# A change to a kernel

A Trainium2 kernel in Tile. Each change is traced through the code before it is run; then its result is given, and at the end why.

## The inputs

From the reference program:

~~~python
D_MODEL = 1024
BATCH = 1
SEQ = 512
DEPTH = 2
RET_HEAD_DIM = 128
RET_WIDTH = D_MODEL // 2
RET_HEADS = RET_WIDTH // RET_HEAD_DIM
HGRN_HEAD_DIM = 128
HGRN_WIDTH = D_MODEL - RET_WIDTH
HGRN_HEADS = HGRN_WIDTH // HGRN_HEAD_DIM
MIX_WIDTH = RET_WIDTH + HGRN_WIDTH
IN_WIDTHS = [RET_WIDTH] * 4 + [HGRN_WIDTH] * 5
IN_COLS = sum(IN_WIDTHS)
RET_CHUNK = 128
HGRN_CHUNK = 64
ROPE_BASE = 10000.0
N_EXPERTS = 16
CAPACITY_FACTOR = 2
EXPERT_FF = 1024
NORM_EPS = 1e-6
kernel_name = "hymba_style_retention_hgrn2_expert_choice_encoder"
_drawn_inputs = setup_inputs
def setup_inputs(seed: int = 0) -> dict:
    key = jax.random.key(seed)
    ks = jax.random.split(key, 14)
    f32 = jnp.float32
    x = jax.random.normal(ks[0], (BATCH, SEQ, D_MODEL), f32)
    norm1_g = 1.0 + 0.02 * jax.random.normal(ks[1], (DEPTH, D_MODEL), f32)
    w_in = jax.random.normal(ks[2], (DEPTH, D_MODEL, IN_COLS), f32) * D_MODEL ** -0.5
    ret_norm_g = 1.0 + 0.02 * jax.random.normal(ks[3], (DEPTH, RET_WIDTH), f32)
    hgrn_norm_g = 1.0 + 0.02 * jax.random.normal(ks[4], (DEPTH, HGRN_WIDTH), f32)
    w_out = jax.random.normal(ks[5], (DEPTH, MIX_WIDTH, D_MODEL), f32) * MIX_WIDTH ** -0.5
    lower_bounds = 0.1 * jax.random.normal(ks[6], (DEPTH, HGRN_WIDTH), f32)
    norm2_g = 1.0 + 0.02 * jax.random.normal(ks[7], (DEPTH, D_MODEL), f32)
    w_router = jax.random.normal(ks[8], (DEPTH, D_MODEL, N_EXPERTS), f32) * D_MODEL ** -0.5
    w_gate = jax.random.normal(ks[9], (DEPTH, N_EXPERTS, D_MODEL, EXPERT_FF), f32) * D_MODEL ** -0.5
    w_up = jax.random.normal(ks[10], (DEPTH, N_EXPERTS, D_MODEL, EXPERT_FF), f32) * D_MODEL ** -0.5
    w_down = jax.random.normal(ks[11], (DEPTH, N_EXPERTS, EXPERT_FF, D_MODEL), f32) * EXPERT_FF ** -0.5
    final_norm_g = 1.0 + 0.02 * jax.random.normal(ks[12], (D_MODEL,), f32)
    return {"x": x, "norm1_g": norm1_g, "w_in": w_in, "ret_norm_g": ret_norm_g,
            "hgrn_norm_g": hgrn_norm_g, "w_out": w_out, "lower_bounds": lower_bounds,
            "norm2_g": norm2_g, "w_router": w_router, "w_gate": w_gate, "w_up": w_up,
            "w_down": w_down, "final_norm_g": final_norm_g}
def setup_inputs(seed=0):
    import zlib
    import numpy as np
    out = dict(_drawn_inputs(seed))
    spreads = {}
    factors = {'ret_norm_g': 8.966,
     'hgrn_norm_g': 8.664,
     'lower_bounds': 7.022,
     'final_norm_g': 8.324,
     'norm2_g': 4.857}
    for name, (base, spread) in spreads.items():
        noise = np.random.default_rng([zlib.crc32(name.encode()), seed]).standard_normal(out[name].shape)
        drawn = base * np.exp(spread * noise) if base else spread * noise
        out[name] = __import__('jax').numpy.asarray(drawn.astype(out[name].dtype))
    for name, factor in factors.items():
        out[name] = (out[name] * factor).astype(out[name].dtype)
    return out
~~~

## The kernel

This version passes the check below. Parts that the changes do not touch are left out, as marked.

~~~python
from collections import deque
from contextlib import ExitStack
import numpy as np
import concourse.bass as bass
import concourse.tile as tile
from concourse import mybir
F32 = mybir.dt.float32
F32R = mybir.dt.float32r
BF = mybir.dt.bfloat16
U8 = mybir.dt.uint8
AF = mybir.ActivationFunctionType
OP = mybir.AluOpType
P = 128
S = 512
D = 1024
NT = S // P
ND = D // P
NH = 4
DEPTH = 2
NE = 16
CAP = 64
EPS = 1e-6
LEVELS = (2, 4, 8, 16, 32, 64)
N_SLOTS = 22
PIECES = ((0, 512), (512, 256), (768, 256))
# ... lines 26 to 56 left out
class Kernel:
    def __init__(self, ctx, tc, a, out, depth=DEPTH, dump=None):
        self.tc, self.nc, self.a, self.out = tc, tc.nc, a, out
        self.depth, self.dump = depth, dump or {}
        pool = lambda name, bufs, **k: ctx.enter_context(tc.tile_pool(name=name, bufs=bufs, **k))
# ... lines 62 to 64 left out
        self.t4 = pool("t4", 6)
# ... lines 66 to 74 left out
    def slot(self, shape, dt=F32):
        if not self.free:
            raise MemoryError(f"no slot: {[t.name for _, t in self.owner.values()]} {list(self.loaded)}")
        i = self.free.popleft()
        self.n += 1
        t = self.sp.tile([P] + list(shape), dt, tag=f"s{i}", name=f"s{i}_{self.n}")
        self.owner[id(t)] = (i, t)
        return t
    def put(self, *tiles):
        for t in tiles:
            i, _ = self.owner.pop(id(t))
            self.free.append(i)
    def tmp2(self, dt=F32, shape=(512,)):
        self.n += 1
        return self.t2.tile([P] + list(shape), dt, tag="t2", name=f"t2_{self.n}")
    def tmp4(self, shape=(1024,), dt=F32):
        self.n += 1
        return self.t4.tile([P] + list(shape), dt, tag="t4", name=f"t4_{self.n}")
    def small(self, shape, dt=F32, tag=None, bufs=None):
        self.n += 1
        tag = tag or "sm" + "x".join(map(str, shape))
        return self.sm.tile([P] + list(shape), dt, tag=tag, name=f"sm_{self.n}", bufs=bufs)
    def pj(self):
        self.n += 1
        return self.ps.tile([P, 512], F32, tag="pj", name=f"pj_{self.n}", bufs=4)
    def pb(self):
        self.n += 1
        return self.ps.tile([P, 512], F32, tag="pb", name=f"pb_{self.n}", bufs=4)
# ... lines 103 to 139 left out
    def pump(self, until=None, ahead=99, kinds=None):
        while self.wq:
            if until is None:
                if not self.free or self.early() >= self.EARLY or kinds and self.wq[0][0][0] not in kinds or \
                        sum(1 for k in self.loaded if not kinds or k[0] in kinds) >= ahead:
                    return
            key = self.wq[0][0]
            self.load(*self.wq.popleft())
            if key == until:
                return
    def load(self, key, src, shape):
        t = self.slot(shape)
        for i, part in enumerate(src if isinstance(src, list) else [src]):
            dst = t[:, i] if isinstance(src, list) else t
            self.nc.sync.dma_start(dst if len(part.shape) > 2 or isinstance(src, list) else dst.rearrange("p k c -> p (k c)"), part)
        self.loaded[key] = t
    def early(self):
        return sum(1 for k in self.loaded if k[1] > self.layer)
    def take(self, key):
        if key not in self.loaded:
            self.pump(until=key)
        return self.loaded.pop(key)
    def consts(self):
        nc, a, cp = self.nc, self.a, self.cp
        self.rows = self.tmp2(shape=(P,))[:16]
        nc.sync.dma_start(self.rows, a["norm1_g"].rearrange("l (h p) -> (l h) p", p=P))
        self.ident = cp.tile([P, P], F32, name="ident")
        nc.sync.dma_start(self.ident, a["ident"])
        self.eps = cp.tile([P, 1], F32, name="eps")
        nc.vector.memset(self.eps, EPS)
        self.root()
        self.pick = cp.tile([P, 2, NH + 32], F32, name="pick")
        nc.vector.memset(self.pick, 0.0)
        for i, x in enumerate((1.0, 0.25)):
            nc.vector.memset(self.pick[:, i, NH:NH + 1], x)
    def norm_gain(self):
        nc = self.nc
        pt = self.pb()
        nc.tensor.transpose(pt[:, :16], self.rows, self.ident[:16, :16])
        self.cols1 = self.cp.tile([P, 16], F32, name="cols1")
        nc.vector.tensor_copy(self.cols1, pt[:, :16])
    def const_rows(self):
        self.rows = self.tmp2(shape=(P,))[:24]
        for i, nm in enumerate(("ret_norm_g", "hgrn_norm_g", "lower_bounds")):
            self.nc.sync.dma_start(self.rows[8 * i:8 * i + 8], self.a[nm].rearrange("l (h p) -> (l h) p", p=P))
        self.rows2 = self.tmp2(shape=(2 * P,))[:8]
        self.nc.sync.dma_start(self.rows2, self.a["norm2_g"].rearrange("l (j p) -> (l j) p", p=2 * P))
    def more_consts(self):
        nc, a, cp = self.nc, self.a, self.cp
        q = nc.gpsimd
        pt = self.pb()
        nc.tensor.transpose(pt[:, :24], self.rows, self.ident[:24, :24])
        for i in range(2):
            nc.tensor.transpose(pt[:, 24 + 8 * i:32 + 8 * i], self.rows2[:, self.apart(0, i)], self.ident[:8, :8])
        self.cols = cp.tile([P, 40], F32, name="cols")
        nc.vector.tensor_copy(self.cols[:, :24], pt[:, :24])
        nc.vector.tensor_copy(self.cols[:, 24:].rearrange("p (j two) -> p two j", two=2),
                              pt[:, 24:40].rearrange("p (two j) -> p two j", two=2))
        self.lmask = cp.tile([P, len(LEVELS), P], U8, name="lmask")
        lm = self.tmp4([len(LEVELS), P])
        q.dma_start(lm, a["lmask"])
        nc.gpsimd.tensor_copy(self.lmask, lm)
        for nm, shape in (("slots", [CAP]), ("sel", [NH + 1 + NT]), ("two", [P]), ("fold", [NE]), ("dec_k", [NH, 2])):
            t = cp.tile([P] + shape, F32, name=nm)
            setattr(self, nm, t)
            q.dma_start(t, a[nm])
        turns = self.tmp2(shape=(P + 2,))
        nc.gpsimd.memset(turns, 0.0)
        nc.gpsimd.memset(self.view(turns, 1, [[2, P // 2 + 1]]), 1.0)
        self.parity = cp.tile([P, P + 2], F32R, name="parity")
        nc.gpsimd.tensor_copy(self.parity, turns)
        self.selR = cp.tile([P, NH + 1], F32R, name="selR")
        nc.gpsimd.tensor_copy(self.selR, self.sel[:, :NH + 1])
        u = self.tmp2(shape=(P,))
        q.dma_start(u, a["upto"])
        self.upto, self.all = cp.tile([P, P], BF, name="upto"), cp.tile([P, P], BF, name="all")
        nc.gpsimd.tensor_copy(self.upto, u)
        nc.gpsimd.memset(self.all, 1.0)
        self.lower_bound()
    def lower_bound(self):
        nc, cp = self.nc, self.cp
        lb = cp.tile([P, 8, 4], F32, name="lbwork")
        l0, l1 = self.cols[:, 16:20], self.cols[:, 20:24]
        v = nc.vector
        v.tensor_tensor(lb[:, 0], l0, l1, op=OP.max)
        v.tensor_tensor(lb[:, 1], l0, lb[:, 0], op=OP.subtract)
        v.tensor_tensor(lb[:, 2], l1, lb[:, 0], op=OP.subtract)
        nc.scalar.activation(lb[:, 1:3], lb[:, 1:3], AF.Exp)
        v.tensor_tensor(lb[:, 3], lb[:, 1], lb[:, 2], op=OP.add)
# ... lines 229 to 231 left out
        v.tensor_tensor(lb[:, 5], lb[:, 1], lb[:, 2], op=OP.add)
        v.tensor_tensor(lb[:, 6], lb[:, 5], lb[:, 1], op=OP.subtract)
        v.tensor_scalar(lb[:, 7], lb[:, 6], -1.0, 1.0, op0=OP.mult, op1=OP.add)
        self.lb, self.omlb = lb[:, 6], lb[:, 7]
    @staticmethod
    def apart(lo, k):
        at = lo + k // 2 * 2 * P + k % 2
        return slice(at, at + 2 * P - 1, 2)
    def view(self, t, off, dims):
        return bass.AP(tensor=t.tensor, offset=t.offset + off, ap=[list(t.ap[0])] + [list(d) for d in dims])
    def squares(self, tt, part, lo, n, engine):
        nc = self.nc
        hv, s = self.h[tt // 2][:, tt % 2, lo:lo + n], self.ss[:, part, tt:tt + 1]
        junk = self.tmp2(BF)[:, :n]
        if engine is nc.scalar:
            nc.scalar.activation(junk, hv, AF.Square, accum_out=s)
        else:
            nc.vector.scalar_tensor_tensor(junk, hv, 1.0, hv, op0=OP.mult, op1=OP.mult, accum_out=s)
    def new_squares(self):
        self.ss = self.small([3, NT], tag="ss", bufs=2)
    def root(self):
        self.nc.scalar.activation(self.small([1], tag="root", bufs=1), self.eps, AF.Sqrt)
    def idle(self, n):
        pt, x = self.pb(), self.picked[0][0].rearrange("p t c -> p (t c)")
        for _ in range(n):
            self.nc.tensor.matmul(pt, lhsT=x[:, :P], rhs=x[:, :512], start=True, stop=True)
    def rstd(self, a, b):
        r = self.small([NT], tag="r")[:, a:b]
        for _ in self.rstd_steps(a, b, r):
            pass
        return r
    def rstd_steps(self, a, b, out):
        nc, v = self.nc, self.nc.vector
        w = self.small([3, NT], tag="rstd")[:, :, a:b]
        v.scalar_tensor_tensor(w[:, 0], self.ss[:, 0, a:b], D * EPS, self.ss[:, 1, a:b], op0=OP.add, op1=OP.add)
        nc.scalar.activation(w[:, 1], w[:, 0], AF.Sqrt, scale=1.0 / D)
        yield
        v.reciprocal(w[:, 1], w[:, 1])
        v.tensor_tensor(w[:, 2], w[:, 1], w[:, 1], op=OP.mult)
        v.scalar_tensor_tensor(w[:, 2], w[:, 2], -0.5 / D, w[:, 0], op0=OP.mult, op1=OP.mult)
        v.scalar_tensor_tensor(out, w[:, 2], 1.5, w[:, 1], op0=OP.add, op1=OP.mult)
    def load_h(self, src):
        self.h = [self.slot([2, D]) for _ in range(2)]
        for tt in range(NT):
            self.nc.sync.dma_start(self.h[tt // 2][:, tt % 2], src[:, tt])
    def begin(self, l):
        self.mix_layer, self.nsplit, self.parts, self.wo = l, 0, {}, {}
        self.turned = {}
    def turn_in(self, ks, banks):
        for tt in range(NT):
            for k, pt in zip(ks, banks):
                self.nc.tensor.transpose(pt[:, tt * P:(tt + 1) * P], self.h[tt // 2][:, tt % 2, k * P:(k + 1) * P],
                                         self.ident)
        self.turned.update(zip(ks, banks))
    def gain1(self, k):
        return self.cols1[:, 8 * self.mix_layer + k:8 * self.mix_layer + k + 1]
    def evacuate_turned(self, k, x, engine):
        if engine is self.nc.scalar:
            engine.activation(x, self.turned[k], AF.Copy, scale=self.gain1(k))
        else:
            engine.tensor_scalar(x, self.turned[k], self.gain1(k), None, op0=OP.mult)
        self.turned[k] = (x,)
    def norm1(self, l):
        nc, v = self.nc, self.nc.vector
        if l == 0:
            self.begin(0)
            self.new_squares()
            self.norm_gain()
            banks = [self.pj() for _ in range(4)] + [self.pb() for _ in range(4)]
            self.turn_in(range(ND), banks)
            for tt in range(NT):
                self.squares(tt, 0, 0, 512, nc.scalar)
                self.squares(tt, 1, 512, 512, v)
        r = self.rstd(0, NT)
        if l > 0:
            self.evacuate_turned(6, self.xg[:, 2], v)
            for t in self.h:
                nc.gpsimd.dma_start(self.hd[:, 2 * self.h.index(t):2 * self.h.index(t) + 2], t)
        self.put(*self.h)
        if l > 0:
            self.split(0)
        self.evacuate_turned(0, self.tmp2(), nc.scalar)
        if l == 0:
            self.split(0)
        pr = self.pj()
        for tt in range(NT):
            nc.tensor.matmul(pr[:, tt * P:(tt + 1) * P], lhsT=r[:, tt:tt + 1].to_broadcast([P, P]), rhs=self.ident,
                             start=True, stop=True)
        rb = self.tmp2()
# ... lines 321 to 323 left out
        for k in range(ND):
            H, L = self.xH[k // 4][:, k % 4], self.xL[k // 4][:, k % 4]
            t = self.turned.pop(k)
            if k % 2 == 0:
                pair = self.tmp4([2, S])
            x = pair[:, k % 2]
            if isinstance(t, tuple):
# ... lines 331 to 334 left out
            if k == 0:
                nc.scalar.activation(rb, pr, AF.Copy)
                v.tensor_tensor(L, x, H, op=OP.subtract)
                if l > 0:
                    self.evacuate_turned(7, self.xg[:, 3], v)
                continue
            if late:
                v.tensor_tensor(*late, op=OP.subtract)
                late = None
            if k % 2:
                nc.gpsimd.tensor_tensor(L, x, H, op=OP.subtract)
            else:
                late = L, x, H
# ... lines 348 to 351 left out
    WAITS, RATE = (1, 1, 2), 0.7
    EARLY = 5
    COSTS = (1.2, 1.3, 0.65, 1.9)
    BUDGET = (1.0, 1.2, 1.0, 0.9, 2.2, 1.3)
    GROUPS = (4, 5, 6, 7, 0, 1, 2, 3, 8)
    def split(self, upto):
        nc = self.nc
        while self.nsplit <= min(upto, 4 * len(self.GROUPS) - 1):
            i = self.nsplit
            self.nsplit += 1
# ... lines 362 to 367 left out
            nc.scalar.activation(wh, src, AF.Copy)
            e = nc.gpsimd if self.GROUPS[i // 4] in (7, 2) and i % 2 or i == 0 else nc.vector
            e.tensor_tensor(low, src, wh, op=OP.subtract)
            self.parts[i] = part
            if jj:
                self.put(self.raw)
    def proj(self, n, natural, evacuate):
        nc = self.nc
        pg = [self.pj() for _ in range(4)]
        for q in range(4):
            self.split(4 * n + q + 1)
            part = self.parts.pop(4 * n + q)
            wh, low = part[:, 0], part[:, 1]
            order = [(c, k2) for k2 in range(2) for c in range(4)] if n == 0 and q < 3 else \
                [(c, k2) for c in range(4) for k2 in range(2)]
            for i, (c, k2) in enumerate(order):
                cs = slice(c * P, (c + 1) * P)
                k = 2 * q + k2
                H, L = wh[:, k2], low[:, k2]
# ... lines 387 to 389 left out
                else:
                    ops = ((H[:, cs], xh), (L[:, cs], xh), (H[:, cs], xl))
                for m, (lhsT, rhs) in enumerate(ops):
                    nc.tensor.matmul(pg[c], lhsT=lhsT, rhs=rhs, start=(k == 0 and m == 0), stop=(k == ND - 1 and m == 2))
                if k == ND - 1:
                    evacuate(c, pg[c])
# ... lines 396 to 399 left out
    def forget(self, l, d, c, ps):
        nc = self.nc
        F, K = self.F[c // 2][:, c % 2, d], self.K[c // 2][:, c % 2, d]
        nc.scalar.activation(F, ps, AF.Sigmoid)
        nc.scalar.activation(K, ps, AF.Sigmoid, scale=-1.0)
        if l > 0:
            lb, om = self.lb[:, c:c + 1], self.omlb[:, c:c + 1]
            nc.vector.tensor_scalar(F, F, om, lb, op0=OP.mult, op1=OP.add)
            nc.vector.tensor_scalar(K, K, om, None, op0=OP.mult)
    def silu_q(self, c, ps):
        nc = self.nc
        if c == 0:
            self.q = self.slot([NH, S])
        sg = self.tmp2()
        nc.scalar.activation(sg, ps, AF.Sigmoid)
        nc.vector.scalar_tensor_tensor(self.q[:, c], ps, P ** -0.5, sg, op0=OP.mult, op1=OP.mult)
    def copy_out(self, name, c, ps):
        if c == 0:
            setattr(self, name, self.slot([NT, 512]))
        self.nc.scalar.activation(getattr(self, name)[:, c], ps, AF.Copy)
    def gate_out(self, name, row, c, ps):
        nc = self.nc
        if c == 0:
            setattr(self, name, self.slot([NH, S]))
        sg = self.tmp2()
        nc.scalar.activation(sg, ps, AF.Sigmoid)
        nc.vector.scalar_tensor_tensor(getattr(self, name)[:, c], ps, self.cols[:, row + c:row + c + 1], sg,
                                       op0=OP.mult, op1=OP.mult)
    def rotate(self, name, c, ps):
        nc = self.nc
        if c == 0:
            setattr(self, name, self.slot([NH, S]))
        dst = getattr(self, name)[:, c]
        sw = self.tmp2()
        nc.scalar.activation(sw[0:64], ps[64:128], AF.Copy)
        nc.scalar.activation(sw[64:128], ps[0:64], AF.Copy)
        nc.vector.tensor_tensor(dst, ps, self.rope[:, 0], op=OP.mult)
        nc.gpsimd.tensor_tensor(sw, sw, self.rope[:, 1], op=OP.mult)
        self.add_late(dst, sw)
    def add_late(self, *sums):
        if self.left:
            dst, x = self.left
            self.nc.vector.tensor_tensor(dst, dst, x, op=OP.add)
        self.left = sums
    def level_keys(self, kt, k0, m):
        kv = kt.rearrange("p (j two i) -> p j two i", two=2, i=m)
        for e in range(2):
            src = k0[:, 1 - e].rearrange("p (j two i) -> p j two i", two=2, i=m)[:, :, e]
            self.nc.scalar.activation(kv[:, :, e], src, AF.Copy)
        return kt
    def hgrn_pair(self, hp):
        nc, v = self.nc, self.nc.vector
        heads = (2 * hp, 2 * hp + 1)
        F, K = self.F[hp], self.K[hp]
        Q = self.slot([2, 2, S])
# ... lines 455 to 481 left out
        X = {}
# ... lines 483 to 515 left out
        W = {}
# ... lines 517 to 554 left out
    def tile_outputs(self, W, val, c, AT, qb, qf):
        nc = self.nc
        po = self.pb()
        for b in range(NT):
            ops = [(val[:, b, c * P:(c + 1) * P], AT[:, b])]
            if b > 0:
                ops.append((W[3][:, b - 1], qf[:, (b - 1) * P:b * P]))
            if b < NT - 1:
                ops.append((W[2][:, b], qb[:, b * P:(b + 1) * P]))
            for i, (lhsT, rhs) in enumerate(ops):
                nc.tensor.matmul(po[:, b * P:(b + 1) * P], lhsT=lhsT, rhs=rhs, start=(i == 0), stop=(i == len(ops) - 1))
        return po
    def hgrn(self):
        for hp in range(2):
            yield from self.hgrn_pair(hp)
        self.put(self.q, self.v2)
# ... lines 571 to 592 left out
    def row(self, r):
        pt = self.pb()
        col = self.selR[:, r:r + 1].to_broadcast([P, P])
        for x in self.rH, self.rL:
            self.nc.tensor.matmul(pt, lhsT=col, rhs=x, start=(x is self.rH), stop=(x is self.rL))
        return pt
    def retention(self):
# ... lines 600 to 605 left out
        W, X, AT = {}, {}, {}
        def keys(c):
            sc, pk = self.pb().rearrange("p (b t) -> p b t", b=NT), self.pb().rearrange("p (b t) -> p b t", b=NT)
            X[c] = self.slot([4, 3, P])
            W[c], AT[c] = [X[c][:, i] for i in range(4)], self.tmp2(shape=(NT, P))
            for b in range(NT):
                bs = slice(b * P, (b + 1) * P)
                nc.tensor.transpose(pk[:, b], self.rk[:, c, bs], self.ident)
                nc.tensor.matmul(sc[:, b], lhsT=self.rk[:, c, bs], rhs=self.rq[:, c, bs], start=True, stop=True)
            for d in range(2):
                nc.scalar.activation(W[c][d], pk[:, 1 - d:4 - d], AF.Copy, scale=self.dec_k[:, c, 1 - d:2 - d])
            nc.vector.tensor_tensor(AT[c], sc, dec_in[:, c, None].to_broadcast([P, NT, P]), op=OP.mult)
        def states(c):
            g = float((1.0 - 2.0 ** (-5.0 - c)) ** P)
            self.states(W[c], self.rv, c, lambda d, b: g)
            q = self.rq[:, c].rearrange("p (b t) -> p b t", b=NT)
            for d in range(2):
                nc.gpsimd.tensor_tensor(W[c][d], q[:, d:d + 3], dec_q[:, c, 1 - d, None].to_broadcast([P, 3, P]),
                                        op=OP.mult)
        def out(c):
            zb, zf = (W[c][d].rearrange("p b t -> p (b t)") for d in range(2))
            po = self.tile_outputs(W[c], self.rv, c, AT[c], zb, zf)
            nc.scalar.activation(self.ro[:, c], po, AF.Copy)
            self.rsq[c] = AT[c].rearrange("p b t -> p (b t)")
            nc.scalar.activation(self.rsq[c], po, AF.Square)
            self.put(X[c])
        for c in range(NH):
            sq = self.hsq if c == 0 else self.tmp2()
            nc.gpsimd.tensor_tensor(sq, self.oh[:, c], self.oh[:, c], op=OP.mult)
            if c > 0:
                nc.gpsimd.tensor_tensor(self.hsq, self.hsq, sq, op=OP.add)
        for c in range(NH + 1):
            if c < NH:
# ... lines 639 to 647 left out
    def mixed(self, k, x):
        for H, L, i in zip(self.mH, self.mL, (0, 2 * P)):
            yield H[:, k], L[:, k], x[:, i:i + 2 * P]
    def norms(self):
# ... lines 652 to 654 left out
        for c in range(NH):
# ... lines 656 to 658 left out
            for H, L, x in self.mixed(c, o):
                nc.scalar.activation(H, x, AF.Copy)
                nc.gpsimd.tensor_tensor(L, x, H, op=OP.subtract)
            yield 1.3
        self.put(self.ro, self.rg)
# ... lines 664 to 667 left out
    def mix_out(self, row, c, ps):
        nc = self.nc
        o = self.oh[:, c]
        sg, w = self.tmp2(), self.tmp2()
        nc.scalar.activation(sg, ps, AF.Sigmoid)
        nc.vector.scalar_tensor_tensor(w, ps, self.cols[:, row + c:row + c + 1], sg, op0=OP.mult, op1=OP.mult)
        nc.vector.tensor_tensor(o, o, w, op=OP.mult)
        for i in (c - 1, c) if c == NH - 1 else (c - 1,):
            if i >= 0:
                for H, L, x in self.mixed(NH + i, self.oh[:, i]):
                    nc.scalar.activation(H, x, AF.Copy)
                    nc.vector.tensor_tensor(L, x, H, op=OP.subtract)
    def wout_split(self, l):
        nc = self.nc
        for f in range(2):
            for j in range(2):
                raw = self.take(("out", l, f, j))
                wh, low = self.slot([4, 512], F32R), self.slot([4, 512], F32R)
                for i in range(2):
                    part = slice(2 * i, 2 * i + 2)
                    nc.scalar.activation(wh[:, part], raw[:, part], AF.Copy)
                    (nc.vector if i or f > j else nc.gpsimd).tensor_tensor(low[:, part], raw[:, part], wh[:, part], op=OP.subtract)
                    yield 0.6
                self.put(raw)
                self.wo[f, j] = (wh, low)
    def lead(self, gen, side=None, budget=0.0):
        credit = 0.0
        for _ in gen:
            self.pump(ahead=2, kinds=("in", "out"))
            credit += budget
            while side is not None and credit > 0.0:
                cost = next(side, None)
                if cost is None:
                    break
                credit -= cost
    def mixer(self, l):
        nc = self.nc
        self.norm1(l)
        self.rope = self.tmp4([2, S])
        nc.sync.dma_start(self.rope, self.a["rope"])
        if l == 0:
            self.const_rows()
        self.lead(self.proj(0, False, self.silu_q))
        if l == 0:
            self.more_consts()
        self.F = [self.slot([2, 2, S]) for _ in range(2)]
        self.K = [self.slot([2, 2, S]) for _ in range(2)]
        for n, d in ((1, 1), (2, 0)):
            self.lead(self.proj(n, False, lambda c, ps: self.forget(l, d, c, ps)))
        self.oh = None
        self.hsq = self.t2.tile([P, S], F32, name=f"hsq{l}", tag="tn", bufs=1)
        hg = self.hgrn()
        B = self.BUDGET
        self.lead(self.proj(3, True, lambda c, ps: self.copy_out("v2", c, ps)), hg, B[0])
        self.left = ()
        for n, nm in ((4, "rq"), (5, "rk")):
            self.lead(self.proj(n, False, lambda c, ps: self.rotate(nm, c, ps)), hg, B[n - 3])
        self.add_late()
        self.lead(self.proj(6, True, lambda c, ps: self.copy_out("rv", c, ps)), hg, B[3])
        wo = self.wout_split(l)
        def eighth():
            yield from hg
            yield from self.retention()
            for _ in range(4):
                yield next(wo)
        side = eighth()
        self.lead(self.proj(7, False, lambda c, ps: self.gate_out("rg", 4 * l, c, ps)), side, B[4])
        for _ in side:
            pass
        def ninth():
            yield from self.norms()
            yield from wo
        side = ninth()
        self.lead(self.proj(8, False, lambda c, ps: self.mix_out(8 + 4 * l, c, ps)), side, B[5])
        for _ in side:
            pass
# ... lines 744 to 748 left out
    def output(self, l):
# ... lines 750 to 754 left out
        self.aff = self.t2.tile([P, S], F32, tag="tn", name=f"rows{l}", bufs=1)[:NE]
        self.picked = {}
        best = self.small([2 * CAP + P], tag="best", bufs=1)[:NE]
        self.best = best[:, :CAP + P], best[:, CAP + P:]
        work, self.later, self.hT = deque(), deque(), {}
        def step(credit):
            while work and next(work[0], True):
                work.popleft()
            while self.later and credit > 0.0:
                cost = self.search()
                if cost is None:
                    self.later.popleft()
                else:
                    credit -= cost
            return min(credit, 0.0)
        credit = 0.0
        for tt, f in [(tt, f) for tt in range(NT) for f in range(2)]:
            ts, fs = slice(tt % 2 * P, (tt % 2 + 1) * P), slice(f * 512, (f + 1) * 512)
            po = self.pj()
            for k in range(ND):
                H, L = (w[:, k % 4] for w in self.wo[f, k // 4])
                xh, xl = (m[tt // 2][:, k, ts] for m in (mH, mL))
                for i, (x, w) in enumerate(((xh, H), (xh, L), (xl, H))):
                    nc.tensor.matmul(po, lhsT=x, rhs=w, start=(k == 0 and i == 0), stop=(k == ND - 1 and i == 2))
                if k > 0:
                    credit = step(credit + (self.RATE if k < 7 else 0))
                if tt == NT - 1 and k % 4 == 3:
                    self.put(*self.wo[f, k // 4])
                    self.pump()
            if f and tt % 2:
                self.put(mH[tt // 2], mL[tt // 2])
                self.pump()
            hv = self.h[tt // 2][:, tt % 2, fs]
            nc.vector.tensor_tensor(hv, hv, po, op=OP.add)
            self.squares(tt, f, f * 512, 512, nc.scalar)
            if tt == NT - 1 and f == 0:
                self.parted(0)
            if tt == NT - 1 and f:
                self.idle(8)
            work.append(self.turn(tt, f))
            if f:
                work.append(self.affinity(tt))
        while work or self.later:
            step(0.6)
    def turn(self, tt, f):
        nc = self.nc
        if tt not in self.hT:
            self.hT[tt] = self.tmp4([ND, P])
        pt = self.pb()
        for k in range(4):
            nc.tensor.transpose(pt[:, k * P:(k + 1) * P],
                                self.h[tt // 2][:, tt % 2, self.apart(4 * f * P, k)], self.ident)
        nc.scalar.activation(self.hT[tt][:, 4 * f:4 * f + 4], pt.rearrange("p (k t) -> p k t", k=4), AF.Copy)
        yield
    def router_weights(self, l):
        nc = self.nc
        self.g2 = self.cols[:, 24 + 8 * l:32 + 8 * l]
        raw = self.tmp2(shape=(ND, NE))
        nc.gpsimd.dma_start(raw.rearrange("p (j k) e -> p j (k e)", k=2),
                            self.a["w_router"][l].rearrange("(j p k) e -> p j (k e)", p=P, k=2))
        self.wr = self.small([ND, 32], tag="wr", bufs=1)
        nc.gpsimd.memset(self.wr, 0.0)
        nc.gpsimd.tensor_tensor(self.wr[:, :, :NE], raw, self.g2[:, :, None].to_broadcast([P, ND, NE]), op=OP.mult)
    def affinity(self, tt):
        nc, v = self.nc, self.nc.vector
        r = self.ra[:, tt, 0:1]
        last = tt == NT - 1
        for _ in self.rstd_steps(tt, tt + 1, r):
            if last:
                nc.scalar.activation(self.small([1], tag="root", bufs=1), self.eps, AF.Exp)
                self.search()
            for _ in range(0 if last else self.WAITS[0]):
                yield
        pt = self.pb()[:, :P]
        for k in range(ND):
            g = k % 4
            nc.tensor.matmul(pt[32 * g:32 * g + 32], lhsT=self.wr[:, k], rhs=self.hT[tt][:, k], start=(k < 4), stop=(k >= 4))
        lt = self.tmp2(shape=(P,))
        if last:
            v.tensor_copy(lt, pt)
        else:
            nc.scalar.activation(lt, pt, AF.Copy)
        if tt < NT - 1:
            yield
        pl = self.pb()[:, :NE]
        nc.tensor.matmul(pl, lhsT=lt, rhs=self.fold, start=True, stop=True)
        if last:
            self.idle(6)
            self.search()
        mx = self.small([2], tag="mx")
        v.tensor_reduce(mx[:, 0:1], pl, axis=mybir.AxisListType.X, op=OP.max)
        v.tensor_scalar(mx[:, 0:1], mx[:, 0:1], r, -1.0, op0=OP.mult, op1=OP.mult)
        a = self.affN[:, tt]
        nc.scalar.activation(a, pl, AF.Exp, scale=r, bias=mx[:, 0:1], accum_out=mx[:, 1:2])
        if last:
            self.search()
        else:
            self.root()
            for _ in range(self.WAITS[1]):
                yield
        v.reciprocal(mx[:, 1:2], mx[:, 1:2])
        v.tensor_scalar(a, a, mx[:, 1:2], None, op0=OP.mult)
        if last:
            self.search()
        for _ in range(0 if last else self.WAITS[2]):
            yield
        pt = self.pb()[:NE, :P]
        nc.tensor.transpose(pt, a, self.ident)
        if last:
            self.idle(16)
        best = self.best
        if tt == 2:
            nc.scalar.activation(best[0][:, CAP:], pt, AF.Copy)
        if tt == 3:
            self.later.append(self.largest(best[0][:, :CAP], pt))
            yield
        nc.scalar.activation(self.aff[:, tt * P:(tt + 1) * P], pt, AF.Copy)
        if tt == 1:
            self.later.append(self.largest(best[0][:, :CAP], self.aff[:, :2 * P]))
        elif tt == 2:
            self.later.append(self.largest(best[1], best[0]))
    def search(self):
        return next(self.later[0], None) if self.later else None
    def largest(self, dst, src):
        v = self.nc.vector
        w = self.tmp2()[:NE, :src.shape[1]]
        for i in range(CAP // 8):
            m8 = dst[:, 8 * i:8 * i + 8]
            v.max(m8, src)
            if i < CAP // 8 - 1:
                v.match_replace(w, m8, src, -1.0)
            src = w
            yield 0.25 + src.shape[1] / 400
    def select(self, l):
        nc, v = self.nc, self.nc.vector
        best = self.best
        a, b = best[1], best[0][:, :CAP]
        last = self.small([1], tag="last", bufs=1)[:NE]
        v.tensor_tensor(a, a, self.view(b, CAP - 1, [[-1, CAP]]), op=OP.max)
        v.tensor_reduce(last, a, axis=mybir.AxisListType.X, op=OP.min)
        pt = self.pb()[:, :NE]
        nc.tensor.transpose(pt, last.to_broadcast([NE, P]), self.ident[:NE, :NE])
        G = self.small([2, NT, NE], BF, tag="G", bufs=1)
        edge = pt[:, None, :].to_broadcast([P, NT, NE])
        v.tensor_tensor(G[:, 0], self.affN, edge, op=OP.is_gt)
        v.tensor_tensor(G[:, 1], self.affN, edge, op=OP.is_equal)
        pc = self.pb()[:, :2 * NT * NE].rearrange("p (a t e) -> p a t e", a=2, t=NT)
        mm = lambda o, w, x, start=False, stop=False: nc.tensor.matmul(o, lhsT=w, rhs=x, start=start, stop=stop)
        mm(pc, self.upto, G, start=True)
        for t in range(NT - 1):
            mm(pc[:, :, t + 1:], self.all, G[:, :, t, None].to_broadcast([P, 2, NT - 1 - t, NE]))
        for t in range(NT):
            mm(pc[:, 1], self.all, G[:, 0, t, None].to_broadcast([P, NT, NE]), stop=(t == NT - 1))
        self.idle(4)
        pos = self.small([2, NT, NE], tag="posN", bufs=1)
        v.tensor_tensor(pos, G, pc, op=OP.mult)
        self.posN = pos[:, 0]
        v.scalar_tensor_tensor(self.posN, pos[:, 0], -1.0, pos[:, 1], op0=OP.add, op1=OP.add)
    def parted(self, u):
        H, L = (self.tmp4([NT, 2 * P], dt=F32R) for _ in range(2))
        for i, h in enumerate(self.h):
            x, ts = h[:, :, u * 2 * P:(u + 1) * 2 * P], slice(2 * i, 2 * i + 2)
            self.nc.scalar.activation(H[:, ts], x, AF.Copy)
            self.nc.vector.tensor_tensor(L[:, ts], x, H[:, ts], op=OP.subtract)
        self.picked[u] = H, L
    def gather(self, g):
        nc, v = self.nc, self.nc.vector
        oh = self.tmp4([NT, 2 * P], dt=F32R)
        self.oh[g] = oh
        for tt in range(NT):
            v.tensor_tensor(oh[:, tt].rearrange("p (e c) -> p e c", c=CAP), self.slots[:, None, :].to_broadcast([P, 4, CAP]),
                            self.posN[:, tt, 4 * g:4 * g + 4, None].to_broadcast([P, 4, CAP]), op=OP.is_equal)
        yield
        if g > 0:
            for u in range(2):
                self.parted(u)
                yield
            self.put(self.xe)
            self.xe = self.slot([ND, 2 * P])
        xe = self.xe
        for u in range(4):
            for ks in ((0,), (1,)) if u == g == 0 else ((2 * u, 2 * u + 1),):
                pt = self.pb()[:, :len(ks) * 2 * P].rearrange("p (k c) -> p k c", c=2 * P)
                for i, k in enumerate(ks):
                    for tt in range(NT):
                        for x in self.picked[u]:
                            nc.tensor.matmul(pt[:, i], lhsT=x[:, tt, k % 2::2], rhs=oh[:, tt], start=(tt == 0 and x is self.picked[u][0]),
                                             stop=(tt == NT - 1 and x is self.picked[u][1]))
                for i, k in enumerate(ks):
                    nc.scalar.activation(xe[:, k], pt[:, i], AF.Copy, scale=self.g2[:, k:k + 1])
                if k == 1 and g == 0:
                    self.parted(1)
                if k % 2 and u < 2:
                    self.parted(u + 2)
                yield
    def factors(self, q):
        nc = self.nc
        pg = self.pb()[:, :2]
        oh = self.oh[q // 2].bitcast(F32)
        for e in range(2):
# ... lines 955 to 962 left out
    def where(self, q):
        nc = self.nc
        pt = self.pb()
        oh = self.oh[q // 2].bitcast(F32)
        for tt in range(NT):
            nc.tensor.transpose(pt[:, tt * P:(tt + 1) * P], oh[:, tt, q % 2 * P:q % 2 * P + P], self.ident)
        ohT = self.tmp2(F32R)
        nc.scalar.activation(ohT, pt, AF.Copy)
        return ohT
    def expert_pair(self, l, q, gather, before):
        nc, v = self.nc, self.nc.vector
        final = q == NE // 2 - 1
        at = q % 2 * P
        pg = [self.pj() for _ in range(4)]
        for j in range(4):
            apart = q == j == 0
            for i in range(4 if apart else 2):
                n = i % 2
                nm = ("w_gate", "w_up")[n]
                if apart:
                    W = [self.take((nm, l, -1, i // 2))]
                    ks = [(i // 2, [W[0][:, e] for e in range(2)])]
                else:
                    W = [self.take((nm, l, 2 * q + e, j)) for e in range(2)]
                    ks = [(2 * j + k2, [w[:, k2] for w in W]) for k2 in range(2)]
                for k, w in ks:
                    for f in range(2):
                        for e in range(2):
                            nc.tensor.matmul(pg[n + 2 * f][e * CAP:(e + 1) * CAP], lhsT=self.xe[:, k, at + e * CAP:at + (e + 1) * CAP],
                                             rhs=w[e][:, f * 512:(f + 1) * 512], start=(k == 0), stop=(k == ND - 1))
                self.put(*W)
                if q == 1 and j == n == 0:
                    self.acc = [self.slot([2, D]) for _ in range(2)]
                self.pump()
                if q == n == 0 and (j > 0 or i > 0):
                    next(self.first, None)
            if j < 1 + q % 2:
# ... lines 1000 to 1005 left out
            if j > 0:
                next(gather, None)
        hid = self.tmp4()
        for f in range(2):
            hv = hid[:, f * 512:(f + 1) * 512]
# ... lines 1011 to 1014 left out
        for _ in gather:
            pass
        for _ in before:
            pass
        if final:
            self.put(self.xe)
            self.pump()
        hT = self.tmp4([ND, P])
        for f in range(2):
            pt = self.pb()
            for k in range(4):
                cols = slice((4 * f + k) * P, (4 * f + k + 1) * P) if final else self.apart(4 * f * P, k)
                nc.tensor.transpose(pt[:, k * P:(k + 1) * P], hid[:, cols], self.ident)
            nc.scalar.activation(hT[:, 4 * f:4 * f + 4], pt.rearrange("p (k c) -> p k c", k=4), AF.Copy)
        yH, yL = [], []
        def weigh(lo, n, py):
            if lo == 0:
                yH.append(self.tmp4(dt=F32R))
                yL.append(self.tmp4(dt=F32R))
            cs = slice(lo, lo + n)
            nc.scalar.activation(yH[0][:, cs], py, AF.Copy, scale=gate)
            v.scalar_tensor_tensor(yL[0][:, cs], py, gate, yH[0][:, cs], op0=OP.mult, op1=OP.subtract)
        def spread(tt, lo, n):
            cs = slice(lo, lo + n)
            pc = self.pb()[:, :n]
            for y in yH[0], yL[0]:
                nc.tensor.matmul(pc, lhsT=ohT[:, tt * P:(tt + 1) * P], rhs=y[:, cs], start=(y is yH[0]), stop=(y is yL[0]))
            dst = (self.h if q >= NE // 2 - 2 else self.acc)[tt // 2][:, tt % 2, cs]
            if q == 0:
                nc.scalar.activation(dst, pc, AF.Copy)
            else:
                v.tensor_tensor(dst, dst, pc, op=OP.add)
        def rest():
            for tt in range(NT):
                for f in range(2):
                    spread(tt, f * 512, 512)
                    yield
        if final:
            last = l == self.depth - 1
            if last:
                self.final_gain()
            else:
# ... lines 1057 to 1060 left out
            for i, (lo, n) in enumerate(PIECES):
                py = self.pb()[:, :n]
                m = 1024 // n
                for j in range(ND // m):
                    W = self.take(("w_down", l, i, j))
                    for k2 in range(m):
                        k = m * j + k2
                        for e in range(2):
                            nc.tensor.matmul(py[e * CAP:(e + 1) * CAP], lhsT=hT[:, k, e * CAP:(e + 1) * CAP],
                                             rhs=W[:, e, k2], start=(k == 0), stop=(k == ND - 1))
                    self.put(W)
                    self.pump()
                    if i > 0 and j == 0:
                        for tt in range(NT):
                            spread(tt, *PIECES[i - 1])
                            self.squares(tt, i - 1, *PIECES[i - 1], nc.scalar)
                            if last and i == 1:
                                nc.gpsimd.tensor_tensor(self.ys[tt // 2][:, tt % 2, :PIECES[0][1]], self.h[tt // 2][:, tt % 2, :PIECES[0][1]],
                                                        self.gf[:, :PIECES[0][1]], op=OP.mult)
                weigh(lo, n, py)
            v.tensor_tensor(self.ss[:, 0], self.ss[:, 0], self.ss[:, 1], op=OP.add)
            if not last:
                self.turn_pieces(1)
            pc = [self.pb()[:, :n] for _ in range(NT)]
            for y in yH[0], yL[0]:
                for tt in range(NT):
                    nc.tensor.matmul(pc[tt], lhsT=ohT[:, tt * P:(tt + 1) * P], rhs=y[:, lo:], start=(y is yH[0]), stop=(y is yL[0]))
            for tt in range(NT):
                dst = self.h[tt // 2][:, tt % 2, lo:]
                v.tensor_tensor(dst, dst, pc[tt], op=OP.add)
                self.squares(tt, 1, lo, n, nc.scalar if tt < NT - 1 else v)
            if not last:
                self.turn_pieces(0)
                self.turn_pieces(2)
            return iter(())
        py = [self.pb() for _ in range(2)]
        for j in range(4):
            W = [self.take(("w_down", l, 2 * q + e, j)) for e in range(2)]
            for k2 in range(2):
                k = 2 * j + k2
                for f in range(2):
                    for e in range(2):
                        nc.tensor.matmul(py[f][e * CAP:(e + 1) * CAP], lhsT=hT[:, k, e * CAP:(e + 1) * CAP],
                                         rhs=W[e][:, k2, f * 512:(f + 1) * 512], start=(k == 0), stop=(k == ND - 1))
            self.put(*W)
            self.pump()
        if q == NE // 2 - 2:
            for tt in range(NT):
                hv = self.h[tt // 2][:, tt % 2]
                nc.gpsimd.tensor_tensor(hv, hv, self.acc[tt // 2][:, tt % 2], op=OP.add)
            self.put(*self.acc)
            self.pump()
        for f in range(2):
            weigh(f * 512, 512, py[f])
        return rest()
    def turn_pieces(self, i):
        lo, n = PIECES[i]
        ks = range(lo // P, (lo + n) // P)
        self.turn_in(ks, [(self.pj if i else self.pb)() for k in ks])
        if i == 1:
            for k in ks:
                self.evacuate_turned(k, self.xg[:, k % 4], self.nc.scalar)
    def ffn(self, l):
        self.select(l)
        self.oh = {}
        self.first = self.gather(0)
        for _ in range(3):
            next(self.first)
        rest = iter(())
        n = NE // 2
        for q in range(n):
            rest = self.expert_pair(l, q, self.gather(q // 2 + 1) if q % 2 and q + 1 < n else iter(()), rest)
    def final_gain(self):
        self.gf = self.slot([2, D])[:, 0]
        row = self.a["final_norm_g"]
        self.nc.gpsimd.dma_start(self.gf, bass.AP(tensor=row.tensor, offset=row.offset, ap=[[0, P], [1, D]]))
        self.ys = [self.slot([2, D]) for _ in range(2)]
    def final(self):
        nc = self.nc
        out = self.out.rearrange("b (t p) d -> p (b t) d", p=P)
        n = PIECES[0][1]
        for b in range(0, NT, 2):
            r = self.rstd(b, b + 2)
            for tt in (b, b + 1):
                y, h = self.ys[tt // 2][:, tt % 2], self.h[tt // 2][:, tt % 2]
                rt = r[:, tt - b:tt - b + 1]
                nc.scalar.activation(y[:, :n], y[:, :n], AF.Copy, scale=rt)
                nc.vector.scalar_tensor_tensor(y[:, n:], h[:, n:], rt, self.gf[:, n:], op0=OP.mult, op1=OP.mult)
                nc.sync.dma_start(out[:, tt], y)
    def body(self):
        self.plan()
        self.xv = self.a["x"].rearrange("b (t p) d -> p (b t) d", p=P)
        self.hd = self.dp.tile([S, D], F32, name="hd").rearrange("(t p) d -> p t d", p=P)
# ... lines 1154 to 1156 left out
        for l in range(self.depth):
            self.layer = l
            self.mixer(l)
            if "mix" in self.dump and l == self.depth - 1:
                self.final_gain()
                for tt in range(NT):
                    nc = self.nc
                    nc.gpsimd.tensor_tensor(self.ys[tt // 2][:, tt % 2, :512], self.h[tt // 2][:, tt % 2, :512],
                                            self.gf[:, :512], op=OP.mult)
                break
            self.ffn(l)
        self.final()
_INS = ["x", "norm1_g", "w_in", "ret_norm_g", "hgrn_norm_g", "w_out", "lower_bounds", "norm2_g", "w_router",
        "w_gate", "w_up", "w_down", "final_norm_g"]
def body(tc, a, out, **kw):
    with ExitStack() as ctx:
        k = Kernel(ctx, tc, a, out, **kw)
        ctx.enter_context(tc.manual_schedule())
        k.body()
def kernel(**inputs):
    import concourse.bacc as bacc
    from concourse.bass_utils import run_bass_kernel_spmd
    nc = bacc.Bacc("TRN2", target_bir_lowering=False, num_devices=1, dynamic_dma_scratch_size=4096)
    host = {n: np.ascontiguousarray(inputs[n]) for n in _INS}
    host.update(shape_constants())
    arrays, aps = {}, {}
    for n, v in host.items():
        arrays[f"in_{n}_dram"] = v
        aps[n] = nc.dram_tensor(f"in_{n}_dram", v.shape, mybir.dt.from_np(v.dtype), kind="ExternalInput").ap()
    out = nc.dram_tensor("out_0_dram", (1, S, D), F32, kind="ExternalOutput").ap()
# ... lines 1187 to 1191 left out
~~~

## The check

Each version is built for the chip and then run in the instruction-level simulator with its race detector on. The run must end, and the outputs must be finite and agree with the reference within bounds. A version can fail by a data race, a semaphore race, a deadlock, NaN or inf, wrong values, a read of memory that it has not written, or a refusal by the build. The simulator fills memory that was never written with NaN and refuses most reads of bytes that still belong to an earlier tile. Tile gives a tile its slot at its first write; tiles of one tag take their slots in the order in which the code first writes them, while other ready work may be reordered; a deadlock over slots is found when the kernel is built.

## Change 1, to the kernel above

~~~diff
--- before.py
+++ after.py
@@ -277,11 +277,11 @@
     def begin(self, l):
         self.mix_layer, self.nsplit, self.parts, self.wo = l, 0, {}, {}
         self.turned = {}
-    def turn_in(self, ks, banks):
-        for tt in range(NT):
-            for k, pt in zip(ks, banks):
-                self.nc.tensor.transpose(pt[:, tt * P:(tt + 1) * P], self.h[tt // 2][:, tt % 2, k * P:(k + 1) * P],
-                                         self.ident)
+    def turn_in(self, ks, banks, by_bank=False):
+        order = [(tt, i) for tt in range(NT) for i in range(len(ks))]
+        for tt, i in sorted(order, key=lambda x: x[1]) if by_bank else order:
+            self.nc.tensor.transpose(banks[i][:, tt * P:(tt + 1) * P],
+                                     self.h[tt // 2][:, tt % 2, ks[i] * P:(ks[i] + 1) * P], self.ident)
         self.turned.update(zip(ks, banks))
     def gain1(self, k):
         return self.cols1[:, 8 * self.mix_layer + k:8 * self.mix_layer + k + 1]
@@ -770,6 +770,8 @@
         credit = 0.0
         for tt, f in [(tt, f) for tt in range(NT) for f in range(2)]:
             ts, fs = slice(tt % 2 * P, (tt % 2 + 1) * P), slice(f * 512, (f + 1) * 512)
+            if tt == NT - 1 and f == 0:
+                self.parted(0, (0,))
             po = self.pj()
             for k in range(ND):
                 H, L = (w[:, k % 4] for w in self.wo[f, k // 4])
@@ -777,7 +779,7 @@
                 for i, (x, w) in enumerate(((xh, H), (xh, L), (xl, H))):
                     nc.tensor.matmul(po, lhsT=x, rhs=w, start=(k == 0 and i == 0), stop=(k == ND - 1 and i == 2))
                 if k > 0:
-                    credit = step(credit + (self.RATE if k < 7 else 0))
+                    credit = step(credit + (self.RATE if k < (6 if tt == NT - 1 and f else 7) else 0))
                 if tt == NT - 1 and k % 4 == 3:
                     self.put(*self.wo[f, k // 4])
                     self.pump()
@@ -788,9 +790,9 @@
             nc.vector.tensor_tensor(hv, hv, po, op=OP.add)
             self.squares(tt, f, f * 512, 512, nc.scalar)
             if tt == NT - 1 and f == 0:
-                self.parted(0)
+                self.parted(0, (1,))
             if tt == NT - 1 and f:
-                self.idle(8)
+                self.idle(4)
             work.append(self.turn(tt, f))
             if f:
                 work.append(self.affinity(tt))
@@ -839,7 +841,7 @@
         pl = self.pb()[:, :NE]
         nc.tensor.matmul(pl, lhsT=lt, rhs=self.fold, start=True, stop=True)
         if last:
-            self.idle(6)
+            self.idle(4)
             self.search()
         mx = self.small([2], tag="mx")
         v.tensor_reduce(mx[:, 0:1], pl, axis=mybir.AxisListType.X, op=OP.max)
@@ -861,7 +863,7 @@
         pt = self.pb()[:NE, :P]
         nc.tensor.transpose(pt, a, self.ident)
         if last:
-            self.idle(16)
+            self.idle(15)
         best = self.best
         if tt == 2:
             nc.scalar.activation(best[0][:, CAP:], pt, AF.Copy)
@@ -905,18 +907,19 @@
             mm(pc[:, :, t + 1:], self.all, G[:, :, t, None].to_broadcast([P, 2, NT - 1 - t, NE]))
         for t in range(NT):
             mm(pc[:, 1], self.all, G[:, 0, t, None].to_broadcast([P, NT, NE]), stop=(t == NT - 1))
-        self.idle(4)
+        self.idle(2)
         pos = self.small([2, NT, NE], tag="posN", bufs=1)
         v.tensor_tensor(pos, G, pc, op=OP.mult)
         self.posN = pos[:, 0]
         v.scalar_tensor_tensor(self.posN, pos[:, 0], -1.0, pos[:, 1], op0=OP.add, op1=OP.add)
-    def parted(self, u):
-        H, L = (self.tmp4([NT, 2 * P], dt=F32R) for _ in range(2))
-        for i, h in enumerate(self.h):
-            x, ts = h[:, :, u * 2 * P:(u + 1) * 2 * P], slice(2 * i, 2 * i + 2)
+    def parted(self, u, tiles=(0, 1)):
+        if u not in self.picked:
+            self.picked[u] = [self.tmp4([NT, 2 * P], dt=F32R) for _ in range(2)]
+        H, L = self.picked[u]
+        for i in tiles:
+            x, ts = self.h[i][:, :, u * 2 * P:(u + 1) * 2 * P], slice(2 * i, 2 * i + 2)
             self.nc.scalar.activation(H[:, ts], x, AF.Copy)
             self.nc.vector.tensor_tensor(L[:, ts], x, H[:, ts], op=OP.subtract)
-        self.picked[u] = H, L
     def gather(self, g):
         nc, v = self.nc, self.nc.vector
         oh = self.tmp4([NT, 2 * P], dt=F32R)
@@ -1081,16 +1084,17 @@
             v.tensor_tensor(self.ss[:, 0], self.ss[:, 0], self.ss[:, 1], op=OP.add)
             if not last:
                 self.turn_pieces(1)
-            pc = [self.pb()[:, :n] for _ in range(NT)]
+            pc = [self.pj()[:, :n] for _ in range(NT)]
             for y in yH[0], yL[0]:
                 for tt in range(NT):
                     nc.tensor.matmul(pc[tt], lhsT=ohT[:, tt * P:(tt + 1) * P], rhs=y[:, lo:], start=(y is yH[0]), stop=(y is yL[0]))
+            if not last:
+                self.turn_pieces(0)
             for tt in range(NT):
                 dst = self.h[tt // 2][:, tt % 2, lo:]
                 v.tensor_tensor(dst, dst, pc[tt], op=OP.add)
                 self.squares(tt, 1, lo, n, nc.scalar if tt < NT - 1 else v)
             if not last:
-                self.turn_pieces(0)
                 self.turn_pieces(2)
             return iter(())
         py = [self.pb() for _ in range(2)]
@@ -1116,7 +1120,7 @@
     def turn_pieces(self, i):
         lo, n = PIECES[i]
         ks = range(lo // P, (lo + n) // P)
-        self.turn_in(ks, [(self.pj if i else self.pb)() for k in ks])
+        self.turn_in(ks, [(self.pj if i == 2 else self.pb)() for k in ks], by_bank=i == 0)
         if i == 1:
             for k in ks:
                 self.evacuate_turned(k, self.xg[:, k % 4], self.nc.scalar)
~~~

### Trace

1. The diff, hunk by hunk.
   - `turn_in`: gains `by_bank`; same transposes, PSUM banks passed as `banks`.
   - `output`: `parted(0, (0,))` before the matmuls of tt=3, f=0; `parted(0, (1,))` after its add; search credit stops at k<6 for the last half; `idle(8)` becomes `idle(4)`.
   - `affinity`: idles 6 to 4 and 16 to 15. `select`: idle 4 to 2.
   - `parted`: takes `tiles`; allocates its two t4 tiles only `if u not in self.picked`.
   - `expert_pair`, final: `pc` on tag pj; `turn_pieces(0)` moved above the adds to h.
   - `turn_pieces`: pieces 0 and 1 on pb, piece 2 on pj.

2. `turn_in`. `order` holds (tt, i). Sorting by i is stable, so bank 0 gets tt=0..3, then bank 1, and so on. `ks` is always a range, so `ks[i]` works. For piece 0 the 16 transposes write columns tt*128 of banks 0..3, all 512 columns each. The set is the same in either order, and a transpose accumulates nothing here. Closed.

3. Early half of `parted(0)`. Does it read h too soon? `tiles=(0,)` reads `self.h[0][:, :, 0:256]`, token tiles 0 and 1. Their adds `hv, hv, po` were traced in the tt=0 and tt=1 trips. The `(1,)` call reads h[1], token tiles 2 and 3, columns 0..255; tt=3, f=0 has added columns 0..511 by then. The two calls write `H[:, 0:2]` and `H[:, 2:4]`, so all four blocks are covered. The first call allocates, the second finds key 0 and fills the same tiles, as intended. Closed.

4. Does `idle` see unwritten bytes? It reads the first 512 columns of `picked[0][0]` flattened, which are blocks 0 and 1, written by the first call. Its calls in `output` and in `affinity(3)` come later. Fewer idle matmuls remove only writes to a bank that nobody reads. Closed.

5. The t4 order around the move. During (2,1), k=1, `step` runs `turn(2, 0)`, so hT[2] is written before H0 and L0; hT[3] comes from `turn(3, 0)`, appended after. The order stays hT0, hT1, hT2, H0, L0, hT3, which is six tiles. No fault here.

6. Search credit. For tt=3, f=1 the k=6 trip adds 0 rather than 0.7. `step` still advances `work`, and the closing `while work or self.later: step(0.6)` drains the rest. `later` stays a FIFO, so `best[0][:, :CAP]` is overwritten by the third search only after the second has finished. Closed.

7. Tail of `expert_pair`. `turn_pieces(1)` takes two pb banks and evacuates both with ACT before anything else asks for pb. `pc` takes four pj banks; `pg` is the earlier holder, its evacuation partly in left-out lines, and the hT transposes consume the resulting `hid` before this. `turn_pieces(0)` then takes four pb banks and reads h columns 0..511, finished by the spreads at i=1; the later adds touch columns 768..1023 only. `turn_pieces(2)` takes two pj banks after the adds that read `pc`. In `norm1`, `pr` finds a third pj bank. Closed on the printed lines.

8. Now the guard in `parted`. Who else calls it? In `gather(0)`: `if k == 1 and g == 0: self.parted(1)`, then `if k % 2 and u < 2: self.parted(u + 2)`, giving 2 and 3. In `gather(g)` with g>0: `for u in range(2): self.parted(u)`, then again u+2 = 2 and 3. `ffn` runs gathers 0, 1, 2 and 3 (g = `q // 2 + 1` at q = 1, 3, 5). `self.picked = {}` stands only in `output`, once a layer, and no printed line removes a key in between.

9. Before the change each call made two fresh t4 tiles, so a pair's last reader was within its own gather. After it, at g=1 the test `u not in self.picked` is false for u=0, and the call writes the pair first made in `output`. Does the split at least hold the right values? h is unchanged until the later experts, so the values would be the same. The question is the slots, not the arithmetic.

10. Lifetimes. `picked[0]` is read by the matmuls of gathers 0, 1, 2 and 3, and rewritten at 1, 2 and 3. The same holds for `picked[1]`, `picked[2]` and `picked[3]`. A tile's release depends on all its accessors, so none of the eight tiles can be released before gather(3). The pool is `self.t4 = pool("t4", 6)`, and every `tmp4` uses the one tag "t4".

11. Count by hand in layer 0, `gather(0)`. The older hT tiles may all be released by then.
   - H0, L0: 2 slots held, from `output`.
   - `oh` of gather 0: 3 held; `where` and `factors` read `self.oh[0]` later, for q = 0 and 1.
   - u=0, k=1: `parted(1)` writes H1 and L1: 5 held.
   - same trip, `parted(2)`: H2 takes the sixth; ACT writes it.
   - L2, first written by the DVE subtract: no slot free.
   
   Even if `oh` were given up, the four pairs alone need 8 slots against 6.

12. Can any order escape? L2 needs a release among H0, L0, oh0, H1, L1, H2. The two pairs and H2 are read by gather(1) matmuls, whose `rhs=oh[:, tt]` is the `oh` of gather(1), a t4 tile first written after L2 in code order. Tiles of one tag are first written in code order, so that `oh` waits behind L2. If oh0's readers could run, its one slot would go to L2, and H3 would then stand before the same wall. Those readers, moreover, serve the expert pair fed by an xe that the rest of gather(0) must fill from `picked[2]` and `picked[3]`. L2 waits for tiles whose last readers wait for L2: a cycle, independent of timing.

13. Weighing. The PSUM moves, the transpose order, the early half and the credit all close. The `if u not in self.picked` guard, added so that two half calls share a pair, also makes every later gather reuse its pairs. Eight t4 tiles stay live in a pool of six, together with `oh`. This arises on every schedule, in the first layer, and slot cycles are found when the kernel is built, before a value could be wrong. The forecast is a deadlock over t4 slots.

Verdict before the run: it deadlocks (chance of passing: 4 in 100).

### Result

The version deadlocked.

~~~text
DeadlockException: Deadlock detected!
Tile t4_389_2821 (needed by I-2823, InstTensorTensor from kernel.py::922) is waiting for a slot of tag 't4' of pool 't4' (bufs=6); all of that tag's slots are held by t4_338_2539, t4_339_2540, t4_383_2789, t4_386_2814, t4_387_2815, t4_388_2820.
Tile s4_404_2918 (needed by I-2919, InstDMACopy from kernel.py::154) is waiting for a slot of tag 's4' of pool 'slots' (bufs=1); all of that tag's slots are held by s4_297_2255.
If the tiles on a line above must be live at the same time, raise bufs= for their tag or give some of them another tag.
  line 1191, in kernel: with tile.TileContext(nc) as tc:
~~~

## Trying a fix

Steps 8 to 12 found this. At 922, I-2823 writes L2 (t4_389_2821); t4_338/339 are H0/L0, t4_383 is oh0, t4_386/387 are H1/L1, t4_388 is H2. The s4 line is likely downstream. Each gather needs fresh pairs; only output's second half call may reuse one.

~~~diff
--- before.py
+++ after.py
@@ -914,5 +914,5 @@
         v.scalar_tensor_tensor(self.posN, pos[:, 0], -1.0, pos[:, 1], op0=OP.add, op1=OP.add)
     def parted(self, u, tiles=(0, 1)):
-        if u not in self.picked:
+        if 0 in tiles:
             self.picked[u] = [self.tmp4([NT, 2 * P], dt=F32R) for _ in range(2)]
         H, L = self.picked[u]
~~~

Every full call and the `(0,)` call now take a fresh pair; only `(1,)` fills the existing one, so all four blocks are written. H0 and L0 end with the u=0 matmuls of `gather(0)`, which precede `parted(2)`, so L2 finds a released slot as in the passing kernel. The remaining risk is the moved PSUM tail: four `pc` banks on pj, then two for piece 2, whose earlier readers all precede them, but some lines there are left out. Chance of passing: 91 in 100.

The patched version passed the check.

The pass confirms the cause, and the patch cures the fault: full calls take fresh pairs again, and `(1,)` still fills the pair that `(0,)` made. The patch gives up none of the change and adds no order beyond that of the slots before it. No other printed place needs mending. The moved PSUM banks, the idle counts and the credit passed together, so no run tested one alone, and the patched version was not run on a chip.

## Why change 1 failed

The deciding rule is that Tile releases a tile only after all its accessors, and that tiles of one tag get their slots in the code's order of first writes. Before the change each `parted` call made its own two tiles, so the u=0 pair ended with its matmuls in `gather(0)` and freed its two slots, one of which L2 could take; H2 got the sixth slot even in the failing build. A pair found by its key instead keeps later gathers among its accessors.

On a chip. The build stops while the instructions are being ordered, so no program exists and nothing reaches a chip.

The trace in hindsight. The forecast was right. Step 8 found that the keys outlive a gather, step 11 counted the holders that the message then listed, and step 12 closed the cycle.

Step 7 rested partly on left-out lines, for the evacuation of `pg`. The pass of the patched version settles its doubts for the check, since the move of `pc` to pj, the earlier `turn_pieces(0)` and `by_bank` all remain there. It also bears out steps 3 to 6: the two half calls, the smaller `idle` counts and the search credit stand in it as the change wrote them.

To carry over. When a helper that made fresh pool tiles on each call is changed to reuse tiles kept under a key, list every later caller before the key is cleared, and count all tiles that stay live to the last reader against the tag's `bufs`.
